# Transformer block with modulated norms, two attention kinds and grouped expert routing

A Trainium2 kernel in Tile, and a series of changes to it. Each change is traced through the code, then its result is given.

The kernel streams weights through a six-slot `Ring` of SBUF tiles, whose loads follow the `release` calls. Attention heads of kinds A and B pass through `weave`, which serves callbacks in `later`, then, when it takes a batch, runs `values` for the batch two before it, `turn` for the batch one before it, and `scores` for the new batch. Between the stages of `scores`, `vec_steps` accumulates modulation columns on the vector engine, and `vec_finish` and `perm_columns` turn them into rows and columns through PSUM. The router then picks experts, and gathered tokens go through gate, up and down products on the tensor engine. Under `tc.manual_schedule()` the code fixes the order of issue, while Tile supplies the semaphores and the slot waits.

## The inputs

The reference program's inputs, by name, type and shape:

~~~text
x: float32 [1, 256, 2048]
c: float32 [1, 2048]
w_ada: float32 [1, 2048, 12288]
b_ada: float32 [1, 12288]
g_mix: float32 [1, 2048]
w_in: float32 [1, 2048, 4608]
sinks_a: float32 [1, 16]
rel_bias_b: float32 [1, 16, 257]
g_out_a: float32 [1, 1024]
g_out_b: float32 [1, 1024]
w_out: float32 [1, 2048, 2048]
g_ffn: float32 [1, 2048]
w_router_group: float32 [1, 2048, 4]
b_router_group: float32 [1, 4]
w_router_expert: float32 [1, 2048, 32]
b_router_expert: float32 [1, 32]
w_gate: float32 [1, 32, 2048, 512]
w_up: float32 [1, 32, 2048, 512]
w_down: float32 [1, 32, 512, 2048]
w_ada_final: float32 [2048, 4096]
b_ada_final: float32 [4096]
g_final: float32 [2048]
~~~

## The kernel

This version passes the check below. Parts that the changes do not touch are left out, as marked.

~~~python
import math
from contextlib import ExitStack
import concourse.bass as bass
import concourse.tile as tile
from concourse import mybir
from concourse._compat import with_exitstack
from concourse.masks import make_identity
F32 = mybir.dt.float32
I32 = mybir.dt.int32
AF = mybir.ActivationFunctionType
ALU = mybir.AluOpType
AX = mybir.AxisListType
PSUM = bass.MemoryType.PSUM
D = 2048
SEQ = 256
EPS = 1e-6
NA = 16
NB = 16
HD = 64
D_IN = 4608
NG, EPG, NE = 4, 8, 32
FE = 512
REL = 257
UW = 384
SLOTS = 32
NEG = -1e30
RING = 6
VECTOR_TILES = [2, 3, 2, 3, 2, 3, 2, 3, 2, 3, 2, 3, 2, 2, 2, 2, 3, 2, 1, 0]
ROW_ADA, ROW_FIN, ROW_MIX, ROW_FFN, ROW_GFIN, ROW_OA, ROW_OB = 0, 24, 32, 36, 40, 44, 46
class Ring:
    def __init__(self, nc, pool, depth):
        self.nc, self.pool, self.depth = nc, pool, depth
        self.items, self.tiles, self.free = [], [], []
    def add(self, shape, source):
        self.items.append((shape, source))
        self.free.append(False)
        return len(self.items) - 1
    def pump(self):
        while len(self.tiles) < len(self.items):
            i = len(self.tiles)
            if i >= self.depth and not all(self.free[: i - self.depth + 1]):
                return
            shape, source = self.items[i]
            t = self.pool.tile([128, 4096], F32, tag="ring", name=f"ring{i}")[:, 0 : math.prod(shape)]
            if len(shape) == 2:
                v = t.rearrange("p (a b) -> p a b", a=shape[0])
            else:
                v = t.rearrange("p (a b c) -> p a b c", a=shape[0], b=shape[1])
            if isinstance(source, list):
                for n, part in enumerate(source):
                    self.nc.sync.dma_start(out=v[:, :, n, :], in_=part)
            else:
                self.nc.sync.dma_start(out=t.rearrange("p (a b) -> p a b", a=shape[0]), in_=source)
            self.tiles.append(v)
    def get(self, i):
        self.pump()
        return self.tiles[i]
    def release(self, i):
        self.free[i] = True
        self.pump()
@with_exitstack
def block_kernel(ctx: ExitStack, tc: tile.TileContext, a: dict):
    nc = tc.nc
    V, S, G, PE = nc.vector, nc.scalar, nc.gpsimd, nc.tensor
    ctx.enter_context(tc.manual_schedule())
    const = ctx.enter_context(tc.tile_pool(name="const", bufs=1))
    ringp = ctx.enter_context(tc.tile_pool(name="ringp", bufs=RING))
    keep = ctx.enter_context(tc.tile_pool(name="keep", bufs=1))
    small = ctx.enter_context(tc.tile_pool(name="small", bufs=2))
# ... lines 70 to 72 left out
    def rows(w, row, n, col, width):
        return w[row : row + 128 * n, col : col + width].rearrange("(k p) n -> p k n", p=128)
# ... lines 75 to 78 left out
    vec_tiles = []
    for name, w, col in (("gt1", ada, 2 * D), ("sh2", ada, 3 * D), ("sc2", ada, 4 * D), ("gt2", ada, 5 * D), ("scf", fin, D), ("shf", fin, 0)):
        for c in (0,) if name == "shf" else (0, 1024):
            vec_tiles += [((name, c // 512), k, 4, 1024, rows(w, k * 512, 4, col + c, 1024)) for k in range(4)]
# ... lines 83 to 85 left out
    order = []
    for (name, h, src), count in zip(pe_tiles, VECTOR_TILES):
        part = ring.add((8, 512), src)
        extra = [(vn, k, n, ring.add((n, width), vs)) for vn, k, n, width, vs in vec_tiles[:count]]
        del vec_tiles[:count]
        order.append((name, h, part, extra))
    assert not vec_tiles
    shf_tiles = [ring.add((4, 1024), rows(fin, 512 * i, 4, 1024, 1024)) for i in range(4)]
    moe_tiles = []
    for g in range(8):
        e0 = 4 * g
        gu = []
        for J in range(4):
            for w in ("w_gate", "w_up"):
                part = a[w][:, J * 512 : (J + 1) * 512, :].rearrange("e (p j) f -> p e (j f)", j=4)
                gu.append([ring.add((2, 4, 512), part[:, e0 + 2 * h : e0 + 2 * h + 2, :]) for h in range(2)])
        dn = []
        if g < 7:
            for fc in range(4):
                part = a["w_down"][:, fc * 128 : (fc + 1) * 128, :].rearrange("e p n -> p e n")
                dn.append([ring.add((2, 2048), part[:, e0 + 2 * h : e0 + 2 * h + 2, :]) for h in range(2)])
        else:
            wd = a["w_down"][e0 : e0 + 4].rearrange("e (f p) n -> p e f n", p=128)
# ... lines 109 to 115 left out
    big = keep.tile([128, 2, D], F32, name="big")
    crow = big[0:16, 0, 0:128]
    S.dma_start(out=crow, in_=a["c"].rearrange("o (k p) -> (o k) p", p=128))
    x1 = keep.tile([128, 2, D], F32, name="x1")
    nc.sync.dma_start(out=x1, in_=a["x"].rearrange("(t p) n -> p t n", p=128))
    ring.pump()
    pr = const.tile([128, 512], F32, name="pr")
# ... lines 123 to 128 left out
    U = a["scratch"]
    ident = const.tile([128, 128], F32, name="ident")
    make_identity(nc, ident)
    ones = const.tile([128, 128], F32, name="ones")
    G.memset(ones, 1.0)
    tri = const.tile([128, 128], F32, name="tri")
    G.iota(tri, pattern=[[1, 128]], base=0, channel_multiplier=-1, allow_small_or_imprecise_dtypes=True)
    V.tensor_scalar(tri, tri, 0.0, None, op0=ALU.is_gt)
    absm = const.tile([128, 256], F32, name="absm")
    G.iota(absm, pattern=[[-1, 256]], base=128, channel_multiplier=1, allow_small_or_imprecise_dtypes=True)
# ... lines 139 to 141 left out
    slot = const.tile([128, 128], F32, name="slot")
    G.iota(slot, pattern=[[1, 128]], base=-1000, channel_multiplier=0, allow_small_or_imprecise_dtypes=True)
    first = const.tile([128, 8], F32, name="first")
    G.iota(first, pattern=[[1, 8]], base=-100, channel_multiplier=0, allow_small_or_imprecise_dtypes=True)
    def pick(r, m):
        return ident[:, r : r + 1].to_broadcast([128, m])
    def rsqrt_mean(src, scale, n, name):
        v = small.tile([128, n], F32, tag=f"rv{n}", name=f"rv_{name}")
        V.tensor_scalar(v, src, scale, EPS, op0=ALU.mult, op1=ALU.add)
        l = small.tile([128, n], F32, tag=f"rl{n}", name=f"rl_{name}")
        S.activation(l, v, AF.Sqrt)
        r = keep.tile([128, n], F32, name=f"r_{name}")
        V.reciprocal(r, l)
        V.tensor_tensor(l, r, r, op=ALU.mult)
        V.tensor_tensor(l, l, v, op=ALU.mult)
        V.tensor_scalar(l, l, -0.5, 1.5, op0=ALU.mult, op1=ALU.add)
        V.tensor_tensor(r, r, l, op=ALU.mult)
        return r
    posk = keep.tile([128, 2, NE], F32, name="posk")
    comb = keep.tile([128, 2, NE], F32, name="comb")
    gsc2 = keep.tile([128, 16], F32, name="gsc2")
    sh2c = keep.tile([128, 16], F32, name="sh2c")
    R = {n: keep.tile([128, 512], F32, name=f"R_{n}") for n in ("gt2", "scf", "shf")}
    cact = keep.tile([128, 16], F32, name="cact")
    rounds = keep.tile([1, NE], I32, name="rounds")
    busy = keep.tile([1, 8], I32, name="busy")
    most = keep.tile([1, 1], I32, name="most")
    with ExitStack() as sa:
        pa = sa.enter_context(tc.tile_pool(name="pa", bufs=1))
        pa2 = sa.enter_context(tc.tile_pool(name="pa2", bufs=2))
        ps = sa.enter_context(tc.tile_pool(name="ps", bufs=2, space=PSUM))
        def bank(tag, name, bufs=2):
            return ps.tile([128, 512], F32, tag=tag, name=name, bufs=bufs)
        pc = bank("m", "pc", 1)
        PE.transpose(pc[:, 0:16], crow, ident[0:16, 0:16])
        ce = pa.tile([128, 16], F32, name="ce")
        S.activation(ce, pc[:, 0:16], AF.Exp, scale=-1.0)
        V.tensor_scalar(ce, ce, 1.0, None, op0=ALU.add)
        V.reciprocal(ce, ce)
        V.tensor_tensor(cact, pc[:, 0:16], ce, op=ALU.mult)
        sinks = const.tile([128, NA], F32, name="sinks")
        S.dma_start(out=sinks, in_=a["sinks_a"].broadcast_to([128, NA]))
        wr = const.tile([128, 16, 36], F32, name="wr")
        br = const.tile([1, 36], F32, name="br")
        S.dma_start(out=br[:, 0:4], in_=a["b_router_group"])
        S.dma_start(out=br[:, 4:36], in_=a["b_router_expert"])
        oT = pa.tile([128, 16, SEQ], F32, name="oT")
        stage = oT[:, 0:4, :].rearrange("p k n -> p (k n)")
        for n0, n, w in ((0, 4, "w_router_group"), (4, 32, "w_router_expert")):
            part = stage[:, n0 * 16 : (n0 + n) * 16]
            S.dma_start(out=part.rearrange("p (J jn) -> p J jn", J=4), in_=a[w].rearrange("(J p j) n -> p J (j n)", p=128, j=4))
            G.tensor_copy(wr[:, :, n0 : n0 + n], part.rearrange("p (k n) -> p k n", k=16))
        rel = oT[0:NB, 4:6, :].rearrange("p k n -> p (k n)")
        S.dma_start(out=rel[:, 0:256], in_=a["rel_bias_b"][:, 1:REL])
        G.tensor_copy(rel[:, 256:UW], rel[:, 255:256].to_broadcast([NB, UW - 256]))
        G.dma_start(out=U, in_=rel[:, 0:UW])
        p0 = bank("t", "p0")
        p1 = bank("t", "p1")
        for q in range(4):
            PE.transpose(p0[:, q * 128 : (q + 1) * 128], pr[:, q * 128 : (q + 1) * 128], ident)
        for q in range(4):
            PE.transpose(p1[:, q * 128 : (q + 1) * 128], pr[:, q:512:4], ident)
        def columns(psum, row, n):
            return psum.rearrange("p (q r) -> p r q", q=4)[:, row : row + n, :]
        bmod = pa.tile([128, 2, 4, 4], F32, name="bmod")
        for s in range(2):
            V.tensor_scalar(bmod[:, s], columns(p0, ROW_ADA + 4 * s, 4), float(s), None, op0=ALU.add)
        gmix = pa.tile([128, 4, 4], F32, name="gmix")
        V.tensor_copy(gmix, columns(p0, ROW_MIX, 4))
        gout = pa.tile([128, 4, 4], F32, name="gout")
        V.tensor_copy(gout, columns(p0, ROW_OA, 4))
        gffn = pa.tile([128, 4, 4], F32, name="gffn")
        V.tensor_copy(gffn, columns(p1, ROW_FFN, 4))
        bsh2 = pa.tile([128, 4, 4], F32, name="bsh2")
        V.tensor_copy(bsh2, columns(p1, ROW_ADA + 12, 4))
        bsc2 = pa.tile([128, 4, 4], F32, name="bsc2")
        V.tensor_scalar(bsc2, columns(p1, ROW_ADA + 16, 4), 1.0, None, op0=ALU.add)
        goutc = gout.rearrange("p r q -> p (r q)")
        ss = pa.tile([128, 2], F32, name="ss")
# ... lines 221 to 223 left out
        hT = pa.tile([128, 16, SEQ], F32, name="hT")
        for t in range(2):
            V.tensor_scalar(big[:, t, :], x1[:, t, :], r1[:, t : t + 1], None, op0=ALU.mult)
        oT_flat = oT.rearrange("p k n -> p (k n)")
        def turn_x():
            for k2 in range(8):
                pt = bank(("w", "s")[k2 % 2], f"xt{k2}")
                for kk in range(2):
                    for t in range(2):
                        c = 2 * k2 + kk
                        PE.transpose(pt[:, kk * 256 + t * 128 : kk * 256 + (t + 1) * 128], big[:, t, c * 128 : (c + 1) * 128], ident)
                S.copy(hT[:, 2 * k2 : 2 * k2 + 2, :].rearrange("p k n -> p (k n)"), pt)
        bflat = big.rearrange("p t n -> p (t n)")
        qA = oT[:, 0:8, :]
# ... lines 238 to 241 left out
        for q, (gemv, parts) in enumerate(first_quarters):
            mods = bank("t", f"mods{q}")
            on_vector = gemv[:3] if q else []
            acc = pa2.tile([128, 1024], F32, tag="acc", name=f"acc_first{q}").rearrange("p (s n) -> p s n", s=2) if q else None
            for i, idx in enumerate(gemv):
                w = ring.get(idx)
                for k in range(4):
                    c = cact[:, 4 * i + k : 4 * i + k + 1]
                    if idx not in on_vector:
                        for s in range(2):
                            r = 64 * s + 32 * (k % 2)
                            PE.matmul(
                                mods[r : r + 32, :], lhsT=c.to_broadcast([128, 32]), rhs=w[:, k, s, :],
                                start=i == len(on_vector) and k < 2, stop=i == 3 and k > 1 and not (q and k == 2), skip_group_check=True,
                            )
                    elif i or k:
                        V.scalar_tensor_tensor(acc, w[:, k], c, acc, op0=ALU.mult, op1=ALU.add)
                    else:
                        V.tensor_scalar(acc, w[:, k], c, None, op0=ALU.mult)
                ring.release(idx)
                if q == 0 and i == 1:
# ... lines 263 to 265 left out
            if q:
                for s in range(2):
                    PE.matmul(mods[64 * s : 64 * s + 32, :], lhsT=ones[:, 0:32], rhs=acc[:, s], start=False, stop=True, skip_group_check=True)
            row = oT_flat[:, 2048 + (q % 2) * 512 : 2560 + (q % 2) * 512]
            S.copy(row, mods)
            pt = bank("t", f"mod{q}")
            for c in range(4):
                PE.transpose(pt[:, c * 128 : (c + 1) * 128], row[:, c * 128 : (c + 1) * 128], ident)
            cols = small.tile([128, 2, 4], F32, tag="mod", name=f"mod{q}")
            V.tensor_reduce(cols, pt.rearrange("p (c s h r) -> p s c h r", c=4, s=2, h=2)[:, :, :, :, 0], axis=AX.X, op=ALU.add)
            V.tensor_tensor(cols, cols, bmod[:, :, q, :], op=ALU.add)
            V.tensor_tensor(cols[:, 1, :], cols[:, 1, :], gmix[:, q, :], op=ALU.mult)
            for c in range(4):
                k = 4 * q + c
                if c % 2:
                    S.activation(hT[:, k, :], hT[:, k, :], AF.Identity, bias=cols[:, 0, c : c + 1], scale=cols[:, 1, c : c + 1])
                else:
                    V.tensor_scalar(hT[:, k, :], hT[:, k, :], cols[:, 1, c : c + 1], cols[:, 0, c : c + 1], op0=ALU.mult, op1=ALU.add)
# ... lines 284 to 301 left out
        for s in range(4):
            dst = qA[:, 2 * s : 2 * s + 2, :].rearrange("p c n -> p (c n)")
            if s % 2:
                S.activation(dst, early[s], AF.Identity, scale=0.125)
            else:
                V.tensor_scalar(dst, early[s], 0.125, None, op0=ALU.mult)
        V.tensor_copy(vA.rearrange("p t n -> p (t n)"), early_v)
        accs = {}
        hflat = hT.rearrange("p k n -> p (k n)")
        gt1bc = hflat[:, 0:D]
        crt = pa.tile([128, 36], F32, name="crt")
        def vec_step(name, k, n, idx, kk):
            w = ring.get(idx)
            c = n * k + kk
            if c == 0:
                accs[name] = pa2.tile([128, 1024], F32, tag="acc", name=f"acc_{name[0]}{name[1]}")[:, 0 : 4096 // n]
                V.tensor_scalar(accs[name], w[:, 0, :], cact[:, 0:1], None, op0=ALU.mult)
            else:
                V.scalar_tensor_tensor(accs[name], w[:, kk, :], cact[:, c : c + 1], accs[name], op0=ALU.mult, op1=ALU.add)
            if kk == n - 1:
                ring.release(idx)
                if c == 15:
                    later.append([3, lambda: vec_finish(name)])
        def vec_steps(most=99):
            while queue and most and not (queue[0][1] == 0 and queue[0][4] == 0 and len(accs) == 2):
                vec_step(*queue.pop(0))
                most -= 1
        def vec_finish(name):
            acc = accs.pop(name)
            name, lead = name
            pm = bank("m", f"pm_{name}{lead}", 1)
            n = acc.shape[1] // 512
            for J in range(n):
                q = 32 * (lead + J)
                PE.matmul(pm[q : q + 32, :], lhsT=ones[:, 0:32], rhs=acc[:, J * 512 : (J + 1) * 512], start=True, stop=name != "gt1")
                if name == "gt1":
                    PE.matmul(pm[q : q + 32, :], lhsT=pick(ROW_ADA + 8 + lead + J, 32), rhs=pr, start=False, stop=True)
            part = slice(32 * lead, 32 * (lead + n))
            r = R[{"sh2": "scf", "sc2": "shf"}.get(name, name)]
            S.copy(r[part, :], pm[part, :])
            if name in ("sh2", "sc2") and lead:
                later.append([1, lambda: perm_columns(name, r)])
        def perm_columns(name, r):
            pm = bank("m", f"pp_{name}", 1)
            for q in range(4):
                PE.transpose(pm[:, q * 128 : (q + 1) * 128], r[:, q:512:4], ident)
            cols = pm.rearrange("p (q r) -> p r q", q=4)[:, 0:128:32, :]
            if name == "sh2":
                V.tensor_tensor(sh2c.rearrange("p (r q) -> p r q", q=4), cols, bsh2, op=ALU.add)
                later.append([1, router_row])
            else:
                g = gsc2.rearrange("p (r q) -> p r q", q=4)
                V.tensor_tensor(g, cols, bsc2, op=ALU.add)
                V.tensor_tensor(g, g, gffn, op=ALU.mult)
        def spread(r, dst, J):
            pm = bank("m", "pm_bc", 1)
            PE.matmul(pm, lhsT=pick(32 * J, 128), rhs=r, start=True, stop=True)
            S.copy(dst[:, J * 512 : (J + 1) * 512], pm)
        def router_row():
            pm = bank("m", "pm_rr", 1)
            PE.matmul(pm[:, 0:36], lhsT=ones[0:1, 0:128], rhs=br, start=True, stop=False)
            for k in range(16):
                PE.matmul(pm[:, 0:36], lhsT=sh2c[:, k : k + 1].to_broadcast([128, 128]), rhs=wr[:, k, :], start=False, stop=k == 15)
            V.tensor_copy(crt, pm[:, 0:36])
        half = {
            "qB0": oT[:, 8:12, :], "kB1": oT[:, 12:16, :],
            "kB0": bflat[:, 1536:2560].rearrange("p (c n) -> p c n", c=4), "vB0": bflat[:, 2560:3584].rearrange("p (t n) -> p t n", t=2),
            "qB1": pa.tile([128, 4, SEQ], F32, name="qB1"), "vB1": pa.tile([128, 2, 512], F32, name="vB1"),
        }
        sq = {"A": pa.tile([128, SEQ], F32, name="sqA"), "B": pa.tile([128, SEQ], F32, name="sqB")}
        rO = {}
        live = {}
        bias_tiles = {}
        def bias_B(pair):
            bt = pa2.tile([128, 2, 256], F32, tag="biasB", name=f"biasB{pair}")
            src = bass.AP(tensor=U.tensor, offset=U.offset + 2 * pair * UW, ap=[[1, 128], [UW, 2], [1, 256]])
            S.dma_start(out=bt, in_=src)
            G.memset(bt[0:64, :, 0:64], NEG)
            bias_tiles[pair] = bt
        def scores(kind, h):
            if kind == "A":
                b, kv = 64 * (h % 2), h // 4
                q, k = qA[b : b + 64, h // 2, :], (kA if kv % 2 == h % 2 else kS)[b : b + 64, kv // 2, :]
                bias = pa2.tile([128, 256], F32, tag="biasA", name=f"biasA{h}")
                G.tensor_scalar(bias, absm, -(2.0 ** (-8.0 * (h + 1) / NA)), None, op0=ALU.mult)
            else:
                i = h % 8
                b = 64 * (i % 2)
                q, k = half[f"qB{h // 8}"][b : b + 64, i // 2, :], half[f"kB{h // 8}"][b : b + 64, i // 2, :]
                bias = bias_tiles[h // 2][:, h % 2, ::-1]
            sp = bank("s", f"sp{kind}{h}")
            PE.matmul(sp[:, 0:128], lhsT=q[:, 0:128], rhs=k[:, 0:128], start=True, stop=True)
            PE.matmul(sp[:, 128:384], lhsT=q[:, 128:256], rhs=k, start=True, stop=True)
            yield
            st = pa2.tile([128, 384], F32, tag="st", name=f"st{kind}{h}")
            m = small.tile([128, 2], F32, tag="mx", name=f"mx{kind}{h}")
            low = -3e38
            V.tensor_tensor_reduce(st[:, 0:128], sp[:, 0:128], bias[:, 128:256], 1.0, low, ALU.add, ALU.max, m[:, 0:1])
            V.tensor_tensor_reduce(st[:, 128:384], sp[:, 128:384], bias, 1.0, low, ALU.add, ALU.max, m[:, 1:2])
            if kind == "B" and h % 2 and h // 2 < 6:
                bias_B(h // 2 + 2)
            if kind == "A":
                V.tensor_scalar(m, m, sinks[:, h : h + 1], -1.0, op0=ALU.max, op1=ALU.mult)
            else:
                V.tensor_scalar(m, m, -1.0, None, op0=ALU.mult)
            yield
            den = small.tile([128, 2], F32, tag="den", name=f"den{kind}{h}")
            S.activation(st[:, 0:128], st[:, 0:128], AF.Exp, bias=m[:, 0:1], accum_out=den[:, 0:1])
            S.activation(st[:, 128:384], st[:, 128:384], AF.Exp, bias=m[:, 1:2], accum_out=den[:, 1:2])
            if kind == "A":
                es = small.tile([128, 2], F32, tag="es", name=f"es{h}")
                S.activation(es, m, AF.Exp, bias=sinks[:, h : h + 1])
            yield
            if kind == "A":
                V.tensor_tensor(den, den, es, op=ALU.add)
            V.reciprocal(den, den)
            G.tensor_scalar(st[:, 0:128], st[:, 0:128], den[:, 0:1], None, op0=ALU.mult)
            G.tensor_scalar(st[:, 128:384], st[:, 128:384], den[:, 1:2], None, op0=ALU.mult)
            live[kind, h] = st
        def turn(kind, h):
            st = live.pop((kind, h))
            tp = bank("t", f"tp{kind}{h}")
            for i in range(3):
                PE.transpose(tp[:, i * 128 : (i + 1) * 128], st[:, i * 128 : (i + 1) * 128], ident)
            pt = pa2.tile([128, 384], F32, tag="pt", name=f"pt{kind}{h}")
            S.copy(pt, tp[:, 0:384])
            live["T", kind, h] = pt
        def values(kind, h):
            pt = live.pop(("T", kind, h))
            c = h // 2
            b = 64 * (h % 2)
            if h % 2 == 0:
                live["o"] = bank("v", f"op{kind}{c}", 1)
            op = live["o"]
            if kind == "A":
                v, col = vA, (h // 4) * 64
            else:
                v, col = half[f"vB{h // 8}"], (h % 8) * 64
            PE.matmul(op[b : b + 64, 0:256], lhsT=v[:, 0, col : col + 64], rhs=pt[:, 0:256], start=True, stop=False, skip_group_check=True)
            PE.matmul(op[b : b + 64, 128:256], lhsT=v[:, 1, col : col + 64], rhs=pt[:, 256:384], start=False, stop=True, skip_group_check=True)
            if h % 2:
                cc = c + (8 if kind == "B" else 0)
                S.activation(oT[:, cc, :], op[:, 0:256], AF.Identity, scale=goutc[:, cc : cc + 1])
                s = sq[kind]
                if c == 0:
                    S.activation(s, op[:, 0:256], AF.Square)
                else:
                    s2 = pa2.tile([128, SEQ], F32, tag="sq", name=f"sq{kind}{c}", bufs=1)
                    S.activation(s2, op[:, 0:256], AF.Square)
                    G.tensor_tensor(s, s, s2, op=ALU.add)
                if h == 15:
                    later.append([1, lambda: norm_o(kind)])
        def norm_o(kind):
            pm = bank("m", f"pn{kind}", 1)
            for t in range(2):
                PE.matmul(pm[:, t : t + 1], lhsT=sq[kind][:, t * 128 : (t + 1) * 128], rhs=ones[:, 0:1], start=True, stop=True)
            rO[kind] = rsqrt_mean(pm[:, 0:2], 1.0 / 1024, 2, f"o{kind}")
        ready, line, later = [], [], []
        def weave(n=1):
            for item in list(later):
                item[0] -= 1
                if item[0] <= 0:
                    later.remove(item)
                    item[1]()
            if not n:
                return
            batch, ready[:] = ready[:n], ready[n:]
            line.insert(0, batch)
            for depth, step in ((2, values), (1, turn)):
                if len(line) > depth:
                    for item in line[depth]:
                        step(*item)
            heads = [scores(*item) for item in batch]
            while heads:
                heads = [x for x in heads if next(x, "end") is None]
                vec_steps(2)
            del line[3:]
        dest = {"qB0": (half["qB0"], 0.125), "qB1": (half["qB1"], 0.125), "kB0": (half["kB0"], 1.0), "kB1": (half["kB1"], 1.0)}
        open_banks = {}
        def in_step(name, h, idx):
# ... lines 482 to 485 left out
            for s in range(2):
# ... lines 487 to 499 left out
                if h == 1:
                    if name[0] == "v":
                        S.copy(half[name][:, s, :], b[s])
                    else:
                        dst, scale = dest[name]
                        S.activation(dst[:, 2 * s : 2 * s + 2, :].rearrange("p c n -> p (c n)"), b[s], AF.Identity, scale=scale)
                weave(2 * s)
                yield
        ss2 = pa.tile([128, 2, 4], F32, name="ss2")
# ... lines 509 to 536 left out
        def router_turns(n):
            for c in range(2):
                tp = bank("t", f"x1t{n}{c}")
                hh = hflat[:, D + 1024 + c * 512 : D + 1024 + (c + 1) * 512].rearrange("p (j n) -> p j n", j=2)
                for j in range(2):
                    for t in range(2):
                        f = n * 512
                        PE.transpose(tp[:, j * 256 + t * 128 : j * 256 + (t + 1) * 128], x1[:, t, f + 2 * c + j : f + 512 : 4], ident)
                for j in range(2):
                    kk = 4 * n + 2 * c + j
                    if j:
                        S.activation(hh[:, j, :], tp[:, j * 256 : (j + 1) * 256], AF.Identity, scale=gsc2[:, kk : kk + 1])
                    else:
                        V.tensor_scalar(hh[:, j, :], tp[:, j * 256 : (j + 1) * 256], gsc2[:, kk : kk + 1], None, op0=ALU.mult)
        def router_products(n):
            if n == 0:
                lg["p"] = bank("v", "lg", 1)
            for c in range(2):
                hh = hflat[:, D + 1024 + c * 512 : D + 1024 + (c + 1) * 512].rearrange("p (j n) -> p j n", j=2)
                for j in range(2):
                    kk = 4 * n + 2 * c + j
                    for t in range(2):
                        PE.matmul(
                            lg["p"][:, t * 64 : t * 64 + 36], lhsT=hh[:, j, t * 128 : (t + 1) * 128], rhs=wr[:, kk, :],
                            start=kk == 0 and t == 0, stop=kk == 15, skip_group_check=True,
                        )
# ... lines 563 to 583 left out
        def shift_step(i):
            w = ring.get(shf_tiles[i])
            for k in range(4):
                for J in (2, 3):
                    PE.matmul(
                        shift[32 * J : 32 * J + 32, :], lhsT=cact[:, 4 * i + k : 4 * i + k + 1].to_broadcast([128, 32]),
                        rhs=w[:, k, (J - 2) * 512 : (J - 1) * 512], start=i + k == 0, stop=i + k == 6, skip_group_check=True,
                    )
            ring.release(shf_tiles[i])
# ... lines 593 to 598 left out
        def tmp(shape, name):
            return keep.tile(shape, F32, name=name)
        sst = tmp([128, 2], "sst")
        V.tensor_reduce(sst, ss2, axis=AX.X, op=ALU.add)
        r2 = rsqrt_mean(sst, 1.0 / D, 2, "n2")
        spare_o = oT.rearrange("p k n -> p (k n)")
        L = tmp([128, 2, 36], "L")
# ... lines 606 to 608 left out
        def over(x, n):
            return x.unsqueeze(2).to_broadcast([128, 2, n])
        def one_hot_max(v, n, name):
            m, mask, low = tmp([128, 2], f"{name}m"), tmp([128, 2, n], f"{name}h"), tmp([128, 2], f"{name}l")
            fb = first[:, 0:n].unsqueeze(1).to_broadcast([128, 2, n])
            V.tensor_reduce(m, v, axis=AX.X, op=ALU.max)
            V.tensor_tensor(mask, v, over(m, n), op=ALU.is_equal)
            V.tensor_tensor(mask, mask, fb, op=ALU.mult)
            V.tensor_reduce(low, mask, axis=AX.X, op=ALU.min)
            V.tensor_tensor(mask, fb, over(low, n), op=ALU.is_equal)
            return m, mask
# ... lines 620 to 623 left out
        pg = tmp([128, 2], "pg")
        hg8 = hg.unsqueeze(3).to_broadcast([128, 2, 4, 8])
        e4, selm = (spare_o[:, 256 + 64 * i : 320 + 64 * i].rearrange("p (t g e) -> p t g e", t=2, g=4) for i in range(2))
        V.tensor_tensor(e4, el, hg8, op=ALU.mult)
        se = tmp([128, 2, 8], "se")
        V.tensor_reduce(se, e4.rearrange("p t g e -> p t e g"), axis=AX.X, op=ALU.add)
        v1, h1 = one_hot_max(se, 8, "a")
        V.scalar_tensor_tensor(se, h1, -3e38, se, op0=ALU.mult, op1=ALU.add)
        v2, h2 = one_hot_max(se, 8, "b")
        h12 = tmp([128, 2, 8], "h12")
        V.tensor_tensor(h12, h1, h2, op=ALU.add)
        V.tensor_tensor(selm, hg8, h12.unsqueeze(2).to_broadcast([128, 2, 4, 8]), op=ALU.mult)
        sel = selm.rearrange("p t g e -> p t (g e)")
        pp = bank("m", "pp", 1)
        PE.matmul(pp[:, 0:32], lhsT=tri, rhs=sel[:, 0, :], start=True, stop=True)
        PE.matmul(pp[:, 32:64], lhsT=ones, rhs=sel[:, 0, :], start=True, stop=False)
        PE.matmul(pp[:, 32:64], lhsT=tri, rhs=sel[:, 1, :], start=False, stop=True)
        for t in range(2):
            PE.matmul(pp[0:32, 64:96], lhsT=ones[:, 0:32], rhs=sel[:, t, :], start=t == 0, stop=t == 1)
# ... lines 643 to 646 left out
    pb1 = ctx.enter_context(tc.tile_pool(name="pb1", bufs=1))
    pb = ctx.enter_context(tc.tile_pool(name="pb", bufs=2))
    psb = ctx.enter_context(tc.tile_pool(name="psb", bufs=1, space=PSUM))
    def mbank(tag, name, bufs):
        return psb.tile([128, 512], F32, tag=tag, name=name, bufs=bufs)
    def spread(r, row, dst, js=range(4)):
        for J in js:
            pm = mbank("m", "bc", 2)
            PE.matmul(pm, lhsT=pick(32 * J, 128), rhs=r, start=True, stop=False)
            PE.matmul(pm, lhsT=pick(row + J, 128), rhs=pr, start=False, stop=True)
            S.copy(dst[:, J * 512 : (J + 1) * 512], pm)
    def place(pk, name):
        pt = pb.tile([128, 2, 4, SLOTS], F32, tag="place", name=f"pl_{name}")
        V.tensor_tensor(
            pt, pk.unsqueeze(3).to_broadcast([128, 2, 4, SLOTS]), slot[:, 0:SLOTS].unsqueeze(1).unsqueeze(1).to_broadcast([128, 2, 4, SLOTS]), op=ALU.is_equal
        )
        pn = pb1.tile([128, 2, 128], F32, tag="placen", name=f"pn_{name}")
        for t in range(2):
            V.tensor_scalar(pn[:, t, :], pt[:, t].rearrange("p e c -> p (e c)"), r2[:, t : t + 1], None, op0=ALU.mult)
        return pt, pn
# ... lines 667 to 683 left out
    def gather(pn, name):
        xg = new_xg(name)
        for q in range(4):
            gather_part(xg, pn, q, name)
        return xg
    def new_xg(name):
        return pb.tile([128, 16, 128], F32, tag="xg", name=f"xg_{name}")
    def scatter_matrix(pt, cb, name):
        pw = pb1.tile([128, 2, 4, SLOTS], F32, tag="placew", name=f"pw_{name}")
        V.tensor_tensor(pw, pt, cb.unsqueeze(3).to_broadcast([128, 2, 4, SLOTS]), op=ALU.mult)
        return turned(pw.rearrange("p t e c -> p t (e c)"), name)
    def turned(pw, name, pool=pb):
        pm = mbank("m", f"sm_{name}", 2)
        for t in range(2):
            PE.transpose(pm[:, t * 128 : (t + 1) * 128], pw[:, t, :], ident)
        sm = pool.tile([128, SEQ], F32, tag="smat", name=f"smat_{name}")
        S.copy(sm, pm[:, 0:SEQ])
        return sm
    def gate_up(bankt, xg, w, J):
        for j in range(4):
            kk = 4 * J + j
            for e in range(4):
                PE.matmul(
                    bankt[32 * e : 32 * e + 32, :], lhsT=xg[:, kk, 32 * e : 32 * e + 32], rhs=w[e // 2][:, e % 2, j, :],
                    start=kk == 0, stop=kk == 15, skip_group_check=True,
                )
    def activate(gp, up, name):
        return combined(silu(gp, name), up, name)
    def silu(gp, name):
        act = pb1.tile([128, 512], F32, tag="act", name=f"act_{name}")
        S.activation(act, gp, AF.Exp, scale=-1.0)
        V.tensor_scalar(act, act, 1.0, None, op0=ALU.add)
        V.reciprocal(act, act)
        V.tensor_tensor(act, act, gp, op=ALU.mult)
        return act
    def combined(act, up, name):
        V.tensor_tensor(act, act, up, op=ALU.mult)
        pm = mbank("m", f"at_{name}", 2)
        aT = pb1.tile([128, 4, 128], F32, tag="actT", name=f"actT_{name}")
        for c in range(4):
            PE.transpose(pm[:, c * 128 : (c + 1) * 128], act[:, c * 128 : (c + 1) * 128], ident)
        S.copy(aT.rearrange("p c n -> p (c n)"), pm)
        return aT
    def down(yp, aT, w, fc):
        for n, y in enumerate(yp):
            for e in range(4):
                PE.matmul(
                    y[32 * e : 32 * e + 32, :], lhsT=aT[:, fc, 32 * e : 32 * e + 32], rhs=w(e)[:, n * 512 : (n + 1) * 512],
                    start=fc == 0, stop=fc == 3, skip_group_check=True,
                )
    def gated(yp, ch, name, pool=pb):
        ys = pool.tile([128, 2, 512], F32, tag="ys", name=f"ys_{name}{ch}")
        for n, y in enumerate(yp):
            gate(ys, y, ch, n)
        return ys
    def gate(ys, y, ch, n):
        c = ch * 1024 + n * 512
        V.tensor_tensor(ys[:, n, :], y, gt2bc[:, c : c + 512], op=ALU.mult)
    def scatter(sm, ys, ch, name, last=False, ns=(0, 1)):
        for n in ns:
            for t in range(2):
                pm = mbank("m", f"sc_{name}{ch}{n}{t}", 2)
                PE.matmul(pm, lhsT=sm[:, t * 128 : (t + 1) * 128], rhs=ys[:, n, :], start=True, stop=True)
                c = slice(ch * 1024 + n * 512, ch * 1024 + (n + 1) * 512)
                V.tensor_tensor(x1[:, t, c], x1[:, t, c], pm, op=ALU.add)
                if last:
                    S.activation(rl, x1[:, t, c], AF.Square, accum_out=ss3[:, t, 2 * ch + n : 2 * ch + n + 1])
                    G.tensor_tensor(big[:, t, c], x1[:, t, c], gscf[:, c], op=ALU.mult)
    gt2bc = pb1.tile([128, D], F32, name="gt2bc")
    ss3 = pb1.tile([128, 2, 4], F32, name="ss3")
# ... lines 754 to 775 left out
    def further_rounds():
        with tc.If(nc.values_load(most[0:1, 0:1], min_val=0, max_val=2) > 0):
            pke = pb1.tile([128, 2], F32, name="pke")
            cbe = pb1.tile([128, 2], F32, name="cbe")
            with tc.For_i(0, 8, 1) as g, tc.If(nc.values_load(busy[0:1, bass.ds(g, 1)], min_val=0, max_val=2) > 0), tc.For_i(g * 4, g * 4 + 4, 1) as e:
# ... lines 781 to 784 left out
                with tc.For_i(0, n_e, 1) as _:
                    V.tensor_scalar(pke, pke, -128.0, None, op0=ALU.add)
                    pnf = pb1.tile([128, 2, 128], F32, tag="placen", name="pn_f")
                    pwf = pb1.tile([128, 2, 128], F32, tag="placew", name="pw_f")
# ... lines 789 to 794 left out
                    for J in range(4):
                        for w, pbk in (("w_gate", gf), ("w_up", uf)):
                            part = pb.tile([128, 4, 512], F32, tag="spare", name="spare")
# ... lines 798 to 805 left out
                    for ch in range(2):
                        ypf = [mbank("y", f"yf{ch}{n}", 4) for n in range(2)]
                        for c2 in range(2):
                            part = pb.tile([128, 2, 1024], F32, tag="spare", name="spare")
# ... lines 810 to 818 left out
    root = pb1.tile([128, 1], F32, name="root")
# ... lines 820 to 822 left out
    def final_scale(b):
        c = slice(b * 512, (b + 1) * 512)
        pm = mbank("m", f"gf{b}", 2)
        PE.matmul(pm, lhsT=pick(ROW_GFIN + b, 128), rhs=pr, start=True, stop=True)
        S.copy(gscf[:, c], pm)
        pm = mbank("m", f"sf{b}", 2)
        PE.matmul(pm, lhsT=pick(32 * b, 128), rhs=R["scf"], start=True, stop=False)
        PE.matmul(pm, lhsT=pick(ROW_FIN + 4 + b, 128), rhs=pr, start=False, stop=True)
        V.scalar_tensor_tensor(gscf[:, c], pm, 1.0, gscf[:, c], op0=ALU.add, op1=ALU.mult)
    after = {}
    for g in range(8):
# ... lines 834 to 845 left out
            def next_place(g=g):
                after["place"] = place(posk[:, :, 4 * g + 4 : 4 * g + 8], f"g{g + 1}")
                after["xg"] = new_xg(f"g{g + 1}")
            def next_gather(q, g=g):
                gather_part(after["xg"], after["place"][1], q, f"g{g + 1}")
# ... lines 851 to 887 left out
        else:
            S.activation(root, ident[:, 0:1], AF.Sqrt)
            rl = pb1.tile([128, 512], F32, tag="act", name="rl")
# ... lines 891 to 904 left out
            ys = pb.tile([128, 2, 512], F32, tag="ys", name="ys_g71")
# ... lines 906 to 914 left out
    sst3 = pb1.tile([128, 2], F32, name="sst3")
# ... lines 916 to 929 left out
def kernel(**inputs):
# ... lines 931 to 943 left out
    for n, v in host.items():
        a[n] = nc.dram_tensor(n, v.shape, mybir.dt.from_np(v.dtype), kind="ExternalInput").ap()
    a["scratch"] = nc.dram_tensor("scratch", (NB, UW), F32, kind="Internal").ap()
    a["out"] = nc.dram_tensor("out", (SEQ, D), F32, kind="ExternalOutput").ap()
# ... lines 948 to 952 left out
~~~

## The check

Each version is built for the chip and then run in the instruction-level simulator with its race detector on. The run must end, and the outputs must be finite and agree with the reference within bounds. A version can fail by a data race (a PSUM bank conflict among them), a semaphore race, a deadlock, NaN or inf, wrong values, a read of memory that it has not written, or a refusal by the build. The simulator fills memory that was never written with NaN and refuses most reads of bytes that still belong to an earlier tile. Tile gives a tile its slot at its first write; tiles of one tag take their slots in the order in which the code first writes them, while other ready work may be reordered; a deadlock over slots is found when the kernel is built.

## Change 1, to the kernel above

~~~diff
--- before.py
+++ after.py
@@ -25,7 +25,7 @@
 SLOTS = 32
 NEG = -1e30
 RING = 6
-VECTOR_TILES = [2, 3, 2, 3, 2, 3, 2, 3, 2, 3, 2, 3, 2, 2, 2, 2, 3, 2, 1, 0]
+VECTOR_TILES = [2, 2, 3, 2, 2, 3, 2, 2, 3, 2, 2, 3, 2, 2, 3, 2, 3, 3, 1, 0]
 ROW_ADA, ROW_FIN, ROW_MIX, ROW_FFN, ROW_GFIN, ROW_OA, ROW_OB = 0, 24, 32, 36, 40, 44, 46
 class Ring:
     def __init__(self, nc, pool, depth):
@@ -360,15 +360,19 @@
         def router_row():
             pm = bank("m", "pm_rr", 1)
             PE.matmul(pm[:, 0:36], lhsT=ones[0:1, 0:128], rhs=br, start=True, stop=False)
-            for k in range(16):
-                PE.matmul(pm[:, 0:36], lhsT=sh2c[:, k : k + 1].to_broadcast([128, 128]), rhs=wr[:, k, :], start=False, stop=k == 15)
+            for i in range(2):
+                part = pa2.tile([128, 384], F32, tag="pt", name=f"rr{i}")
+                each = part[:, 0:288].rearrange("p (k n) -> p k n", k=8)
+                V.tensor_tensor(each, wr[:, 8 * i : 8 * i + 8, :], sh2c[:, 8 * i : 8 * i + 8].unsqueeze(2).to_broadcast([128, 8, 36]), op=ALU.mult)
+                V.tensor_reduce(part[:, 288:324], each.rearrange("p k n -> p n k"), axis=AX.X, op=ALU.add)
+                PE.matmul(pm[:, 0:36], lhsT=ones, rhs=part[:, 288:324], start=False, stop=i == 1)
             V.tensor_copy(crt, pm[:, 0:36])
         half = {
             "qB0": oT[:, 8:12, :], "kB1": oT[:, 12:16, :],
             "kB0": bflat[:, 1536:2560].rearrange("p (c n) -> p c n", c=4), "vB0": bflat[:, 2560:3584].rearrange("p (t n) -> p t n", t=2),
             "qB1": pa.tile([128, 4, SEQ], F32, name="qB1"), "vB1": pa.tile([128, 2, 512], F32, name="vB1"),
         }
-        sq = {"A": pa.tile([128, SEQ], F32, name="sqA"), "B": pa.tile([128, SEQ], F32, name="sqB")}
+        sq = dict.fromkeys("AB", pa.tile([128, SEQ], F32, name="sqs"))
         rO = {}
         live = {}
         bias_tiles = {}
@@ -382,7 +386,7 @@
             if kind == "A":
                 b, kv = 64 * (h % 2), h // 4
                 q, k = qA[b : b + 64, h // 2, :], (kA if kv % 2 == h % 2 else kS)[b : b + 64, kv // 2, :]
-                bias = pa2.tile([128, 256], F32, tag="biasA", name=f"biasA{h}")
+                bias = pa2.tile([128, 256], F32, tag="biasA", name=f"biasA{h}", bufs=1)
                 G.tensor_scalar(bias, absm, -(2.0 ** (-8.0 * (h + 1) / NA)), None, op0=ALU.mult)
             else:
                 i = h % 8
@@ -415,14 +419,15 @@
             if kind == "A":
                 V.tensor_tensor(den, den, es, op=ALU.add)
             V.reciprocal(den, den)
-            G.tensor_scalar(st[:, 0:128], st[:, 0:128], den[:, 0:1], None, op0=ALU.mult)
-            G.tensor_scalar(st[:, 128:384], st[:, 128:384], den[:, 1:2], None, op0=ALU.mult)
-            live[kind, h] = st
+            dg = pa2.tile([128, 2, 128], F32, tag="dg", name=f"dg{kind}{h}")
+            for i in range(2):
+                S.activation(dg[:, i, :], ident, AF.Identity, scale=den[:, i : i + 1])
+            live[kind, h] = st, dg
         def turn(kind, h):
-            st = live.pop((kind, h))
+            st, dg = live.pop((kind, h))
             tp = bank("t", f"tp{kind}{h}")
             for i in range(3):
-                PE.transpose(tp[:, i * 128 : (i + 1) * 128], st[:, i * 128 : (i + 1) * 128], ident)
+                PE.matmul(tp[:, i * 128 : (i + 1) * 128], lhsT=st[:, i * 128 : (i + 1) * 128], rhs=dg[:, min(i, 1), :], start=True, stop=True)
             pt = pa2.tile([128, 384], F32, tag="pt", name=f"pt{kind}{h}")
             S.copy(pt, tp[:, 0:384])
             live["T", kind, h] = pt
~~~

This changes VECTOR_TILES, sums router_row products in "pt" tiles on the vector engine, shares one sqs buffer, single-buffers biasA, and normalises probabilities through diagonal dg matmuls. Two things are to be checked: whether router_row's "pt" tiles can get slots without waiting on values calls issued after router_row's own matmuls, and whether norm_o("A") reads sqs before head kind B overwrites it.

`weave` serves `later` first, then calls `values` on `line[2]`, then `turn` on `line[1]`. `perm_columns` queues `router_row` in `later`; `sh2` is the second of six names in `vec_tiles`, and `vec_steps(2)` advances it inside `while heads:`, so heads are in flight. Each `turn` writes one "pt" tile, last read by the second matmul of `values`. With pairs of heads, the `later` loop finds 2 of 2 "pt" slots held.

`V.tensor_tensor(each, ...)` needs another "pt" slot for `rr0`. The matmul with `lhsT=ones` needs that product's sum. Under `tc.manual_schedule()` the pair's `values` matmuls stand behind it, and the Trainium skill's page "TensorE: Matmul & The Clock Gate" says that MATMULs start in program order. The product waits for a slot, the slot for `values`, `values` for the router matmul, and that matmul for the product.

`norm_o("A")` has a delay of 1, so it is issued before any `values` call after head 15's pair. It takes no "pt" slot and does not break the circle.

Verdict: it deadlocks.

Result: the version deadlocked.

~~~text
DeadlockException: Deadlock detected!
Tile rr0_1662 (needed by I-1663, InstTensorTensor from kernel.py::366) is waiting for a slot of tag 'pt' of pool 'pa2' (bufs=2); all of that tag's slots are held by ptA14_1589, ptA15_1595.
Tile ring60_1691 (needed by I-1692, InstDMACopy from kernel.py::53) is waiting for a slot of tag 'ring' of pool 'ringp' (bufs=6); all of that tag's slots are held by ring54_1454, ring55_1502, ring56_1566, ring57_1568, ring58_1620, ring59_1641.
If the tiles on a line above must be live at the same time, raise bufs= for their tag or give some of them another tag.
  line 953, in kernel: with tile.TileContext(nc) as tc:
~~~

## Change 2, to the kernel above

This one passes the check and is taken as given; a later change starts from it.

~~~diff
--- before.py
+++ after.py
@@ -368,7 +368,7 @@
             "kB0": bflat[:, 1536:2560].rearrange("p (c n) -> p c n", c=4), "vB0": bflat[:, 2560:3584].rearrange("p (t n) -> p t n", t=2),
             "qB1": pa.tile([128, 4, SEQ], F32, name="qB1"), "vB1": pa.tile([128, 2, 512], F32, name="vB1"),
         }
-        sq = {"A": pa.tile([128, SEQ], F32, name="sqA"), "B": pa.tile([128, SEQ], F32, name="sqB")}
+        sq = dict.fromkeys("AB", pa.tile([128, SEQ], F32, name="sqs"))
         rO = {}
         live = {}
         bias_tiles = {}
~~~

## Change 3, to the kernel above

~~~diff
--- before.py
+++ after.py
@@ -360,8 +360,12 @@
         def router_row():
             pm = bank("m", "pm_rr", 1)
             PE.matmul(pm[:, 0:36], lhsT=ones[0:1, 0:128], rhs=br, start=True, stop=False)
-            for k in range(16):
-                PE.matmul(pm[:, 0:36], lhsT=sh2c[:, k : k + 1].to_broadcast([128, 128]), rhs=wr[:, k, :], start=False, stop=k == 15)
+            for i in range(2):
+                part = pa2.tile([128, 384], F32, tag="pt", name=f"rr{i}")
+                each = part[:, 0:288].rearrange("p (k n) -> p k n", k=8)
+                V.tensor_tensor(each, wr[:, 8 * i : 8 * i + 8, :], sh2c[:, 8 * i : 8 * i + 8].unsqueeze(2).to_broadcast([128, 8, 36]), op=ALU.mult)
+                V.tensor_reduce(part[:, 288:324], each.rearrange("p k n -> p n k"), axis=AX.X, op=ALU.add)
+                PE.matmul(pm[:, 0:36], lhsT=ones, rhs=part[:, 288:324], start=False, stop=i == 1)
             V.tensor_copy(crt, pm[:, 0:36])
         half = {
             "qB0": oT[:, 8:12, :], "kB1": oT[:, 12:16, :],
~~~

This replaces router_row's sixteen broadcast matmuls with vector products and reductions in two "pt" tiles, each summed over partitions by a matmul with ones. Two things are to be checked: whether the "pt" slots those tiles need are released by work issued ahead of router_row's matmuls, and whether the two partial sums plus br equal the original sixteen-term product in every row of pm.

The tag "pt" has 2 slots in `pa2`. A `turn` loop over a pair of heads writes both, and the last reader of each is the second matmul of `values`, in the next `weave` call that takes a batch. `perm_columns` queues `router_row` in `later`, which `weave` serves ahead of `values`. So `router_row` runs with 2 of 2 slots held.

`V.tensor_tensor(each, ...)` is the first write of `rr0` and waits for a slot. `V.tensor_reduce` follows it, and the matmul with `rhs=part[:, 288:324]` waits for that sum. The `values` matmuls come later in the code, which `tc.manual_schedule()` keeps; the Trainium skill's page "TensorE: Matmul & The Clock Gate" has MATMULs start in program order. They cannot pass the router matmul, so no slot is freed. The vector engine stops as well, and the `vec_step` readers and matmuls behind the two stalls keep `Ring` slots from coming free.

The sums themselves agree: each `part` adds eight `k` per partition, `ones` adds 128 partitions into every row, and `br` opens the group with `start=True`. The build stops on the slots.

Verdict: it deadlocks.

Result: the version deadlocked.

~~~text
DeadlockException: Deadlock detected!
Tile rr0_1576 (needed by I-1577, InstTensorTensor from kernel.py::366) is waiting for a slot of tag 'pt' of pool 'pa2' (bufs=2); all of that tag's slots are held by ptA12_1467, ptA13_1473.
Tile ring60_1629 (needed by I-1630, InstDMACopy from kernel.py::53) is waiting for a slot of tag 'ring' of pool 'ringp' (bufs=6); all of that tag's slots are held by ring54_1445, ring55_1447, ring56_1499, ring57_1523, ring58_1570, ring59_1572.
If the tiles on a line above must be live at the same time, raise bufs= for their tag or give some of them another tag.
  line 952, in kernel: with tile.TileContext(nc) as tc:
~~~

## Change 4, on top of change 2

~~~diff
--- before.py
+++ after.py
@@ -360,8 +360,12 @@
         def router_row():
             pm = bank("m", "pm_rr", 1)
             PE.matmul(pm[:, 0:36], lhsT=ones[0:1, 0:128], rhs=br, start=True, stop=False)
-            for k in range(16):
-                PE.matmul(pm[:, 0:36], lhsT=sh2c[:, k : k + 1].to_broadcast([128, 128]), rhs=wr[:, k, :], start=False, stop=k == 15)
+            for i in range(2):
+                part = pa2.tile([128, 384], F32, tag="pt", name=f"rr{i}")
+                each = part[:, 0:288].rearrange("p (k n) -> p k n", k=8)
+                V.tensor_tensor(each, wr[:, 8 * i : 8 * i + 8, :], sh2c[:, 8 * i : 8 * i + 8].unsqueeze(2).to_broadcast([128, 8, 36]), op=ALU.mult)
+                V.tensor_reduce(part[:, 288:324], each.rearrange("p k n -> p n k"), axis=AX.X, op=ALU.add)
+                PE.matmul(pm[:, 0:36], lhsT=ones, rhs=part[:, 288:324], start=False, stop=i == 1)
             V.tensor_copy(crt, pm[:, 0:36])
         half = {
             "qB0": oT[:, 8:12, :], "kB1": oT[:, 12:16, :],
~~~

With sqs already shared by both head kinds, this moves router_row's products into two "pt" tiles on the vector engine, followed by matmuls with ones. Two things are to be checked: whether norm_o("A") still reads sqs before kind B overwrites it, and whether each "pt" tile in router_row can obtain a slot without depending on values matmuls that come later on the tensor engine.

`values` queues `norm_o` with a delay of 1 when `h == 15`, and `weave` serves `later` before its `values` loop. The two matmuls that read `sq["A"]` are therefore issued ahead of any `values` call after head 15's pair, as in the version it starts from. `sqs` lives in `pa` and takes no "pt" slot, so this place is untouched.

`router_row` is also run from `later`. At that moment the pair last turned holds 2 of 2 "pt" slots, because its `values` calls come after the `later` loop. The first write of `rr0`, `V.tensor_tensor(each, ...)`, waits for one of the two.

A slot comes free only after both matmuls of a `values` call have read its `pt`. Those matmuls follow the router's `lhsT=ones` matmul in the code, `tc.manual_schedule()` keeps that order, and the tensor engine starts MATMULs in program order. The router matmul needs `part[:, 288:324]` from `V.tensor_reduce`, which needs `rr0` written. Slot, `values`, router matmul and product each wait on the next, and none can move.

Verdict: it deadlocks.

Result: the version deadlocked.

~~~text
DeadlockException: Deadlock detected!
Tile rr0_1575 (needed by I-1576, InstTensorTensor from kernel.py::366) is waiting for a slot of tag 'pt' of pool 'pa2' (bufs=2); all of that tag's slots are held by ptA12_1466, ptA13_1472.
Tile ring60_1628 (needed by I-1629, InstDMACopy from kernel.py::53) is waiting for a slot of tag 'ring' of pool 'ringp' (bufs=6); all of that tag's slots are held by ring54_1444, ring55_1446, ring56_1498, ring57_1522, ring58_1569, ring59_1571.
If the tiles on a line above must be live at the same time, raise bufs= for their tag or give some of them another tag.
  line 952, in kernel: with tile.TileContext(nc) as tc:
~~~

## Change 5, to the kernel above

~~~diff
--- before.py
+++ after.py
@@ -446,7 +446,7 @@
                 if c == 0:
                     S.activation(s, op[:, 0:256], AF.Square)
                 else:
-                    s2 = pa2.tile([128, SEQ], F32, tag="sq", name=f"sq{kind}{c}", bufs=1)
+                    s2 = pa2.tile([128, 384], F32, tag="pt", name=f"sq{kind}{c}")[:, 0:SEQ]
                     S.activation(s2, op[:, 0:256], AF.Square)
                     G.tensor_tensor(s, s, s2, op=ALU.add)
                 if h == 15:
~~~

This moves the temporary square s2 in values from its own single-buffered "sq" tag to the two-slot "pt" tag that turn also uses. Two things are to be checked: whether the slot s2 takes belongs to a pt whose last values matmul is already issued, and whether the next turn can obtain both its "pt" slots once G.tensor_tensor has read s2.

`values` pops its `pt` and issues two matmuls, the second reading `pt[:, 256:384]`, before it reaches `if h % 2`. For a pair, the even head's two matmuls are issued earlier still. When `S.activation(s2, op[:, 0:256], AF.Square)` wants a "pt" slot, one slot belongs to the odd head's `pt`, whose two reading matmuls already stand ahead in the code. None of those matmuls reads `s2`, so the wait ends. The 384-column slot is 1536 bytes per partition and `s2` uses 256 columns, 1024 bytes.

`G.tensor_tensor(s, s, s2, op=ALU.add)` is the only reader of `s2` and is issued directly after it. `weave` finishes the whole `values` loop before the `turn` loop. The first new `pt` can use the remaining attention slot, and the second can use the slot that this addition frees. The Trainium skill's page "PSUM — Partial Sum Buffer" calls the ScalarE and GpSimdE queues strict FIFO; the square precedes `S.copy(pt, tp[:, 0:384])` on ScalarE, and the addition needs nothing from that copy. Every wait points backward, so up to three tiles per pair pass through two slots.

Verdict: it passes the check.

Result: the version passed the check.
